# A change to a kernel

A Trainium2 kernel in raw Bass. Each change is traced through the code before it is run; then its result is given, and at the end why.

## The inputs

From the reference program:

~~~python
D_MODEL = 1024
BATCH = 1
SEQ = 512
DEPTH = 2
N_HEADS = 4
HEAD_DIM = D_MODEL // N_HEADS
BLOCK = 128
D_FF = 2816
N_EXPERTS = 8
TOP_K = 2
D_FF_EXPERT = D_FF // 4
PLE_DIM = 256
N_A = DEPTH // 2
N_B = DEPTH - N_A
N_DENSE = (DEPTH + 1) // 2
N_MOE = DEPTH // 2
DEEPNORM_ALPHA = (2.0 * DEPTH) ** 0.25
DEEPNORM_BETA = (8.0 * DEPTH) ** -0.25
FORGET_BIAS_INIT = 2.0
LN_EPS = 1e-5
kernel_name = "yoco_stickbreak_fox_moe_deepnorm"
_drawn_inputs = setup_inputs
def setup_inputs(seed: int = 0) -> dict:
    key = jax.random.key(seed)
    ks = jax.random.split(key, 20)
    d = D_MODEL
    f32 = jnp.float32
    sd = d ** -0.5
    beta = DEEPNORM_BETA
    nrm = lambda k, shape: jax.random.normal(k, shape, f32)
    x = nrm(ks[0], (BATCH, SEQ, d))
    p = nrm(ks[1], (DEPTH, BATCH, SEQ, PLE_DIM))
    qkv_col_scale = jnp.concatenate([jnp.ones((2 * d,), f32), jnp.full((d,), beta, f32)])
    a_w_qkv = nrm(ks[2], (N_A, d, 3 * d)) * sd * qkv_col_scale
    a_w_o = nrm(ks[3], (N_A, d, d)) * sd * beta
    kvf_col_scale = jnp.concatenate([jnp.ones((d,), f32), jnp.full((d,), beta, f32),
                                     jnp.ones((N_HEADS,), f32)])
    kvf_w = nrm(ks[4], (d, 2 * d + N_HEADS)) * sd * kvf_col_scale
    kvf_b_f = FORGET_BIAS_INIT + 0.1 * nrm(ks[5], (N_HEADS,))
    b_w_q = nrm(ks[6], (N_B, d, d)) * sd
    b_w_o = nrm(ks[7], (N_B, d, d)) * sd * beta
    ffn_w_gu = nrm(ks[8], (N_DENSE, d, 2 * D_FF)) * sd
    ffn_w_down = nrm(ks[9], (N_DENSE, D_FF, d)) * (D_FF ** -0.5) * beta
    moe_w_router = nrm(ks[10], (N_MOE, d, N_EXPERTS)) * sd
    moe_w_gu = nrm(ks[11], (N_MOE, N_EXPERTS, d, 2 * D_FF_EXPERT)) * sd
    moe_w_down = nrm(ks[12], (N_MOE, N_EXPERTS, D_FF_EXPERT, d)) * (D_FF_EXPERT ** -0.5) * beta
    ple_w_proj = nrm(ks[13], (DEPTH, PLE_DIM, d)) * (PLE_DIM ** -0.5) * beta
    ple_w_gate = nrm(ks[14], (DEPTH, d, d)) * sd
    ln_g = 1.0 + 0.02 * nrm(ks[15], (DEPTH, 2, d))
    ln_b = 0.02 * nrm(ks[16], (DEPTH, 2, d))
    return {"x": x, "p": p, "a_w_qkv": a_w_qkv, "a_w_o": a_w_o,
            "kvf_w": kvf_w, "kvf_b_f": kvf_b_f, "b_w_q": b_w_q, "b_w_o": b_w_o,
            "ffn_w_gu": ffn_w_gu, "ffn_w_down": ffn_w_down,
            "moe_w_router": moe_w_router, "moe_w_gu": moe_w_gu, "moe_w_down": moe_w_down,
            "ple_w_proj": ple_w_proj, "ple_w_gate": ple_w_gate,
            "ln_g": ln_g, "ln_b": ln_b}
def setup_inputs(seed=0):
    import zlib
    import numpy as np
    out = dict(_drawn_inputs(seed))
    spreads = {}
    factors = {'kvf_b_f': 64.0}
    for name, (base, spread) in spreads.items():
        noise = np.random.default_rng([zlib.crc32(name.encode()), seed]).standard_normal(out[name].shape)
        drawn = base * np.exp(spread * noise) if base else spread * noise
        out[name] = jnp.asarray(drawn.astype(out[name].dtype))
    for name, factor in factors.items():
        out[name] = (out[name] * factor).astype(out[name].dtype)
    return out
~~~

## The kernel

This version passes the check below. Parts that the changes do not touch are left out, as marked.

~~~python
from contextlib import ExitStack
import concourse.bass as bass
from concourse import mybir
F32 = mybir.dt.float32
R32 = mybir.dt.float32r
U32 = mybir.dt.uint32
I32 = mybir.dt.int32
ACT = mybir.ActivationFunctionType
ALU = mybir.AluOpType
AX = mybir.AxisListType
P = 128
SEQ = 512
D = 1024
KD = D // P
TT = SEQ // P
H = 4
DH = D // H
# ... lines 18 to 20 left out
NE = 8
# ... lines 22 to 33 left out
RAW = 4
SPLIT = 2
DEEP = 4
CH = 1536
# ... lines 38 to 40 left out
PHASES = [
# ... lines 42 to 44 left out
    ("proj1", 4, KP * 256), ("moe", NE * 12, 4 * FC[0]), ("gate1", 8, KD * P),
]
BASE, SIZE, COUNT, NEXT_SIZE = {}, {}, {}, {}
_at = 0
for _n, (_name, _count, _size) in enumerate(PHASES):
    BASE[_name], SIZE[_name], COUNT[_name] = _at, _size, _count
# ... lines 51 to 53 left out
assert all(b % RAW == 0 for b in BASE.values())
# ... lines 55 to 57 left out
def by_tiles(eng, count, body):
    with eng.If(count < 2):
        body(1)
    with eng.Else():
        with eng.If(count < 3):
            body(2)
        with eng.Else():
            body(4)
def experts(nc, eng):
    return nc.Fori(0, NE, engines=[eng.engine], hint_back_edge=True, head_slot={eng.engine: 0})
L0 = BASE["moe"]
SLOTS = 6
def slot_loads(e, c):
    return (L0 // RAW if c % SLOTS < RAW else 0) + 12 // SLOTS * e + c // SLOTS + 1
def low_count(e, c):
    return L0 + 12 * e + c + 1
# ... lines 74 to 77 left out
def share(t, n):
    return 1 if t < n - 1 else TT - n + 1
DRAINED, _n = {}, 0
for _name in ("q0", "k0", "v0", "o0", "gu", "down", "proj0", "gate0", "q1", "k1", "v1", "o1", "proj1", "turn", "gate1"):
# ... lines 82 to 90 left out
GATED = {"gu": 0, "gate0": KF, "gate1": KF + KD}
def ahead_of(name, j, q):
    if name in EARLY and isinstance(q, int) and RAW * q + j < BASE[name] + 2:
        return [j + 2] if j == 0 else []
    return [j + 1]
def quads(eng, name, step, peel=False, unrolled=False):
    first, rounds = BASE[name] // RAW, COUNT[name] // RAW
# ... lines 98 to 111 left out
def build(nc, x, p, a_w_qkv, a_w_o, kvf_w, kvf_b_f, b_w_q, b_w_o, ffn_w_gu, ffn_w_down,
          moe_w_router, moe_w_gu, moe_w_down, ple_w_proj, ple_w_gate, ln_g, ln_b, out):
    with ExitStack() as ctx:
        base = (nc.sbuf_base + 63) // 64 * 64
        place = [base]
        def at(name, shape, dt, offset):
            return nc.alloc_sbuf_tensor_at(name, shape, dt, offset=offset)
# ... lines 119 to 125 left out
        def sem(name):
            return ctx.enter_context(nc.semaphore(name))
# ... lines 128 to 131 left out
        raw = [sb(f"raw{i}", [P, CH]) for i in range(RAW)]
        w_hi = [sb(f"w_hi{i}", [P, CH], R32) for i in range(SPLIT)]
        w_lo = [sb(f"w_lo{i}", [P, CH], R32) for i in range(SPLIT)]
        ring = raw + [at(f"ring{i}", [P, CH], F32, base + 6 * i * 1024) for i in range(SLOTS - RAW)]
# ... lines 136 to 152 left out
        g_row = at("g_row", [P, D], F32, place[0])
        p_tok = sb("p_tok", [P, TT, PD])
        f_row = at("f_row", [H, SEQ], F32, place[0])
        b_row = at("b_row", [P, D], F32, place[0])
# ... lines 157 to 184 left out
        G = (place[0] + 63) // 64 * 64
        KB = 1024
        assert G + 96 * KB <= nc.sbuf_usable_end, (G, nc.sbuf_usable_end)
        x_tok = at("x_tok", [P, TT, D], F32, G)
# ... lines 189 to 193 left out
        v_hi = at("v_hi", [P, TT, D], R32, G + 64 * KB)
        v_lo = at("v_lo", [P, TT, D], R32, G + 80 * KB)
# ... lines 196 to 206 left out
        xg = at("xg", [P, TT, D], F32, G + 52 * KB)
        x_rows = at("x_rows", [P, TT, D], F32, G + 68 * KB)
        y_tok = at("y_tok", [P, TT, D], F32, G + 52 * KB)
# ... lines 210 to 218 left out
        lane_ids = at("lane_ids", [P, P], F32, G + 42 * KB)
        tile_ids = at("tile_ids", [P, SLOT_TILES], F32, G + 43 * KB)
        spare = at("spare", [P, 1], F32, G + 43 * KB + 256)
        logits_e = at("logits_e", [NE, SEQ], F32, G + 94 * KB)
        place_c = at("place_c", [P, SLOT_TILES], F32, G + 93 * KB + 256)
        past = [at(f"past{i}", [P, SLOT_TILES], F32, G + 93 * KB + 512 + 256 * i) for i in range(2)]
        w_hi += [at(f"w_hi{i}", [P, CH], R32, G + (68 + 12 * (i - SPLIT)) * KB) for i in range(SPLIT, DEEP)]
        w_lo += [at(f"w_lo{i}", [P, CH], R32, G + (74 + 12 * (i - SPLIT)) * KB) for i in range(SPLIT, DEEP)]
        y_one = at("y_one", [P, TT, D], F32, G + 16 * KB)
        y_two = at("y_two", [P, TT, D], F32, G + 32 * KB)
        row_stats = at("row_stats", [P, 5, TT], F32, G + 92 * KB + 672)
        proj_tok = at("proj_tok", [P, TT, D], F32, G)
# ... lines 231 to 237 stand in the diff
        gate_lo = w_lo + [at(f"gate_lo{i}", [P, 2 * 512], R32, raw_mem + 6 * i * KB) for i in range(RAW)]
        wt = at("wt", [P, 4, KD, SEQ], R32, G)
        narrow = [[at(f"narrow{h}_{i}", [P, TRI - SEQ], R32, G + 4 * h * KB + 16 * i * KB) for i in range(2)] for h in range(H)]
        wide = [[at(f"wide{h}_{i}", [P, SEQ], R32, G + 4 * h * KB + 32 * KB + 2 * i * KB) for i in range(2)] for h in range(H)]
        sp_narrow = [at(f"sp_narrow{h}", [P, TRI - SEQ], F32, G + 4 * h * KB + 48 * KB) for h in range(H)]
        tail = [raw_mem + (6 * i + 4) * KB for i in range(RAW + 2 * SPLIT)]
        t_side = at("t_side", [P, SEQ], R32, tail[0])
        s_all = at("s_all", [P, SEQ], F32, tail[1])
        log_f = at("log_f", [P, TT, P], F32, tail[2])
        w_f_hi = at("w_f_hi", [P, KD, H], R32, tail[1])
        w_f_lo = at("w_f_lo", [P, KD, H], R32, tail[1] + 4 * KD * H)
        turn_r = at("turn_r", [P, P], R32, tail[3])
# ... lines 250 to 254 left out
        x_dram = nc.dram_tensor("x_dram", (SEQ, D), F32, kind="Internal").ap()
        y_dram = nc.dram_tensor("y_dram", (2 * SEQ + P, D), F32, kind="Internal").ap()
        raw_loaded = [sem(f"raw_loaded{i}") for i in range(SLOTS)]
# ... lines 258 to 263 left out
        hi_ready = sem("hi_ready")
        lo_ready = sem("lo_ready")
# ... lines 266 to 342 left out
        indexed = sem("indexed")
        xg_loaded = sem("xg_loaded")
        first_turned = sem("first_turned")
        xg_turned = sem("xg_turned")
        xg_hi_ready = sem("xg_hi_ready")
        xg_ready = sem("xg_ready")
        silu_ready = sem("silu_ready")
        he_ready = sem("he_ready")
        he_turned = sem("he_turned")
        het_hi_ready = sem("het_hi_ready")
        het_ready = sem("het_ready")
        banks_out = sem("banks_out")
        rows_stored = sem("rows_stored")
# ... lines 356 to 362 stand in the diff
        first_added = sem("first_added")
        second_added = sem("second_added")
        centre_ready = sem("centre_ready")
        gained = sem("gained")
        spread_ready = sem("spread_ready")
        root_ready = sem("root_ready")
        scale_ready = sem("scale_ready")
        x3_ready = sem("x3_ready")
        x3_turned = sem("x3_turned")
        x3_hi = sem("x3_hi")
        x3_lo = sem("x3_lo")
        gate_done = sem("gate_done")
        sig_ready = sem("sig_ready")
# ... lines 376 to 379 left out
        def view(slot, k):
            return raw[slot][:, :].rearrange("p (k n) -> p k n", k=k)
        def flat(slot, k, n):
            return ring[slot][:, 0:k * n].rearrange("p (k n) -> p k n", k=k)
# ... lines 384 to 387 left out
        def _(sp_eng):
            def slot_free(q, j):
                sp_eng.wait_ge(lo_ready, 4 * q + j - RAW + 1)
            def from_cols(w, col0, k=KD, n=P):
                def step(q, i, j, last):
                    if not isinstance(q, int) or q > 0:
                        slot_free(q, j)
                    sp_eng.dma_start(flat(j, k, n), cols(w, col0 + (RAW * i + j) * n, n)).then_inc(raw_loaded[j], 16)
# ... lines 396 to 405 left out
            def v_step(w, col0):
                wv = w.rearrange("(g k p) n -> g p k n", p=P, g=2)
                def step(q, i, j, last):
                    slot_free(q, j)
                    sp_eng.dma_start(flat(j, 4, 256), wv[j % 2][:, :, bass.ds(col0 + (2 * i + j // 2) * 256, 256)]
                                     ).then_inc(raw_loaded[j], 16)
                return step
            def gu_step(q, i, j, last):
                slot_free(q, j)
                sp_eng.dma_start(flat(j, KD, P), cols(ffn_w_gu[0], (2 * i + j // 2) * P + (j % 2) * FF)
                                 ).then_inc(raw_loaded[j], 16)
            def down_step(q, i, j, last):
                wd = ffn_w_down[0].rearrange("(g k p) n -> g p k n", p=P, g=2)
                slot_free(q, j)
                sp_eng.dma_start(flat(j, KF // 2, P), wd[j % 2][:, :, bass.ds((2 * i + j // 2) * P, P)]
                                 ).then_inc(raw_loaded[j], 16)
            def load_small():
                sp_eng.dma_start(w_f[:, :, :], cols(kvf_w, 2 * D, H)).then_inc(small_loaded, 16)
# ... lines 424 to 434 left out
            quads(sp_eng, "k0", from_cols(a_w_qkv[0], D))
            quads(sp_eng, "v0", v_step(a_w_qkv[0], 2 * D))
# ... lines 437 to 444 left out
            quads(sp_eng, "v1", v_step(kvf_w, D))
# ... lines 446 to 448 left out
            q0 = BASE["moe"] // RAW
            sp_eng.wait_ge(turned, KD + 1 + 2 * KP)
            sp_eng.wait_ge(mean_done, 3)
            for row, w in ((g_row, ln_g), (b_row, ln_b)):
                sp_eng.dma_start(row[:, :], w.rearrange("l w d -> (l w) d")[3:4, :].to_broadcast([P, D])).then_inc(rows_loaded, 16)
            def raw_free(e, c):
                if c < RAW:
                    sp_eng.wait_ge(lo_ready, L0 - RAW + c + 1)
                elif c < SLOTS:
                    sp_eng.wait_ge(rows_copied, TT)
                e, c = (e, c - SLOTS) if c >= SLOTS else (e - 1, c + 12 - SLOTS)
                sp_eng.wait_ge(lo_ready, low_count(e, c))
            with experts(nc, sp_eng) as e:
                for c in range(8):
# ... lines 463 to 465 left out
                    raw_free(e, c)
                    sp_eng.dma_start(flat(c % SLOTS, 4, FC[half]), src.rearrange("e (k p) n -> p (e k) n", p=P)
                                     ).then_inc(raw_loaded[c % SLOTS], 16)
                for c in range(4):
                    full, r0, col = (3, 2)[c // 2], c // 2 * 3 * P, c % 2 * 512
                    raw_free(e, 8 + c)
                    src = moe_w_down[0][bass.ds(e, 1), r0:r0 + full * P, col:col + 512]
                    s = (8 + c) % SLOTS
                    sp_eng.dma_start(flat(s, 3, 512)[:, 0:full, :], src.rearrange("e (k p) n -> p (e k) n", p=P)
                                     ).then_inc(raw_loaded[s], 16)
                    if c >= 2:
                        src = moe_w_down[0][bass.ds(e, 1), (KE - 1) * P:FE, col:col + 512]
# ... lines 478 to 491 stand in the diff
                sp_eng.dma_start(y_one[:, t, :], y_dram[t * P:(t + 1) * P, :]).then_inc(y_first_loaded[t], 16)
# ... lines 493 to 501 stand in the diff
                    sp_eng.wait_ge(out_ready, 2 * t + h + 1)
                    sp_eng.dma_start(out.rearrange("b (t p) d -> (b p) t d", p=P)[:, t, f], y_one[:, t, f]).then_inc(out_stored, 16)
            sp_eng.wait_ge(out_stored, 16 * 2 * TT)
        @block.gpsimd
        def _(pool):
            fills = [(ident, 0.0), (ones, 1.0), (mean_f, 1.0 / D), (neg_incl_f, -1.0), (cum, 1.0), (keep, 1.0),
                     (floor_a, 0.0), (clip_b, 0.0)]
            for t, v in fills:
                last = pool.memset(t[:, :], v)
            last.then_inc(built, 1)
            pool.wait_ge(built, 1)
            cuts = [(ident, ALU.not_equal, 1.0, 1, -1),
# ... lines 514 to 538 left out
            def gather_rows(rows, count_e):
                def body(n):
                    for t in range(n):
                        pool.indirect_dma_start(
                            xg[:, t, :], None, x_dram,
                            bass.IndirectOffsetOnAxis(ap=rows[:, t:t + 1], axis=0)
                        ).then_inc(xg_loaded, 16 * share(t, n))
                by_tiles(pool, count_e, body)
# ... lines 547 to 550 left out
            def store_rows(e):
                def store(n):
                    for t in range(n):
                        pool.indirect_dma_start(y_dram, bass.IndirectOffsetOnAxis(ap=store_i[:, t:t + 1], axis=0),
                                                y_tok[:, t, :], None).then_inc(y_stored, 16 * share(t, n))
                pool.tensor_copy(store_i[:, :], place_i[:, bass.ds(TT * e, TT)]).then_inc(indexed, 1)
                pool.wait_ge(indexed, 2 * e + 2)
                pool.wait_ge(banks_out, 8 * e + 16)
                by_tiles(pool, pool.value_load(tiles_i[0:1, bass.ds(e, 1)], min_val=1, max_val=TT), store)
            gather_rows(token_i, first_count)
            pool.wait_ge(xg_turned, TT)
            gather(1, 1)
            with nc.Fori(0, NE - 1, engines=[pool.engine], hint_back_edge=True, head_slot={pool.engine: 0}) as e:
                store_rows(e)
                pool.wait_ge(y_stored, 16 * TT * e + 16 * TT)
# ... lines 566 to 576 stand in the diff
                pe.matmul(o, s_hi, m_hi, start=start, stop=False, skip_group_check=True)
                pe.matmul(o, s_hi, m_lo, start=False, stop=False, skip_group_check=True)
                return pe.matmul(o, s_lo, m_hi, start=False, stop=stop, skip_group_check=True)
            def weights(q, j):
                pe.wait_ge(lo_ready, 4 * q + j + 1)
            def gate_weights(c):
                pe.wait_ge(lo_ready, low_count(NE, c))
            def expert_weights(e, c):
                pe.wait_ge(lo_ready, low_count(e, c))
            def free_of(value):
                if not isinstance(value, int) or value > 0:
                    pe.wait_ge(drained, value)
            def tiles(name, m_hi, m_lo, ahead=0, slots=SPLIT, arriving=None, between={}, mixed_before=None):
                def step(q, i, j, last):
# ... lines 591 to 617 left out
                    elif j == 0:
# ... lines 619 to 629 left out
            def value_chunk(l, c):
                weights(BASE[VALUES[l]] // RAW + c // RAW, c % RAW)
# ... lines 632 to 675 left out
            def embed_rows(j):
# ... lines 677 to 680 left out
                weights(BASE["proj1"] // RAW, j)
# ... lines 682 to 876 left out
            def count(e):
                return pe.value_load(tiles_i[0:1, bass.ds(e, 1)], min_val=1, max_val=TT)
            def turn_tile(t):
                for k in range(KD):
                    mm = pe.transpose(bank[6 - t % 2 * 2 + k // 4][:, k % 4 * P:(k % 4 + 1) * P],
                                      xg[:, t, k * P:(k + 1) * P], ident[:, :])
                return mm
            def turn_first(e):
                pe.wait_ge(xg_loaded, 16 * TT * e + 16 * TT)
                turn_tile(0).then_inc(first_turned, 1)
            def turn_x(e, count_e):
                def body(n):
                    pe.wait_ge(first_turned, e + 1)
                    pe.nop().then_inc(xg_turned, share(0, n))
                    for t in range(1, n):
                        if t >= 2:
                            pe.wait_ge(xg_ready, TT * e + t - 1)
                        turn_tile(t).then_inc(xg_turned, share(t, n))
                by_tiles(pe, count_e, body)
            q0 = BASE["moe"] // RAW
# ... lines 897 to 912 left out
            def turn_hidden(e, half, n):
                for t in range(n):
# ... lines 915 to 918 left out
                    mm.then_inc(he_turned, share(t, n))
            def expert(e):
                here, after = count(e), count(e + 1)
                def body(n):
                    for c in range(8):
                        expert_weights(e, c)
                        if c == 0:
                            pe.wait_ge(xg_ready, TT * e + TT)
# ... lines 927 to 949 left out
                            mm = second_half(t, 1, n)
                        mm.then_inc(chunk_done, 1)
                    if n > 2:
                        pe.wait_ge(het_ready, 8 * e + 2 * TT)
                    turn_first(e + 1)
                    pe.wait_ge(het_ready, 8 * e + 2 * TT)
                    turn_x(e + 1, after)
                    for c in range(2 if n <= 2 else 1, 4):
                        expert_weights(e, 8 + c)
                        if c == 1:
                            pe.wait_ge(xg_ready, TT * e + 2 * TT)
                        for t in range(n):
                            mm = second_half(t, c, n)
# ... lines 963 to 970 stand in the diff
            pe.wait_ge(banks_out, 8 + 8 * NE)
            def turn_x3(t):
                for h in range(2):
                    if t >= 2:
                        pe.wait_ge(x3_lo, 2 * (t - 2) + h + 1)
                    pe.wait_ge(x3_ready, 2 * t + h + 1)
                    for k in range(4):
                        mm = pe.transpose(bank[4 + t % 2 * 2 + h][:, k * P:(k + 1) * P],
                                          y_two[:, t, (4 * h + k) * P:(4 * h + k + 1) * P], ident[:, :])
                    mm.then_inc(x3_turned, 1)
            pe.wait_ge(xg_ready, TT * NE + TT)
            turn_x3(0)
            for t in range(TT):
                for h in range(2):
# ... lines 985 to 994 stand in the diff
                            pe.wait_ge(x3_lo, 2 * t + c // 2 + 1)
                        for kk in range(2):
                            w, k = slice(kk * 512, (kk + 1) * 512), 2 * c + kk
                            mm = mm3(bank[t % 2 * 2 + h][:, :], turned3_hi[t % 2][:, k, :], turned3_lo[t % 2][:, k, :],
                                     gate_hi[4 * h + c][:, w], gate_lo[4 * h + c][:, w], k == 0, k == KD - 1)
                    mm.then_inc(gate_done, 1)
        @block.scalar
        def _(act):
            def split_hi(q, j, n, last64=None):
                act.wait_ge(raw_loaded[j], 16 * (q + 1))
                if not isinstance(q, int) or 4 * q + j >= SPLIT:
                    act.wait_ge(chunk_done, 4 * q + j - 1)
                if last64 is None:
                    act.copy(w_hi[j % 2][:, 0:n], raw[j][:, 0:n]).then_inc(hi_ready, 1)
                else:
                    act.wait_ge(last_loaded[j // 2], last64)
                    act.copy(w_hi[j % 2][:, 0:1024], raw[j][:, 0:1024])
                    act.copy(w_hi[j % 2][0:FE_LAST, 1024:1536], raw[j][0:FE_LAST, 1024:1536]).then_inc(hi_ready, 1)
            def second_early(name):
                split_hi(BASE[name] // RAW, 1, SIZE[name])
            def ahead(name, q, j, last):
                n = NEXT_SIZE[name] if last else SIZE[name]
                for c in ahead_of(name, j, q) if n else []:
                    split_hi(q + c // RAW, c % RAW, n)
            def deep_ahead(q, i, j):
                if 4 * i + j + DEEP - 1 < COUNT["gate1"]:
                    c = 4 * q + j + DEEP - 1
                    act.wait_ge(raw_loaded[c % RAW], 16 * (c // RAW + 1))
                    act.wait_ge(chunk_done, c + 1 - DEEP)
                    act.copy(w_hi[c % DEEP][:, 0:SIZE["gate1"]], raw[c % RAW][:, 0:SIZE["gate1"]]).then_inc(hi_ready, 1)
# ... lines 1025 to 1032 left out
            def split_value(l, c):
                c += BASE[VALUES[l]]
                split_hi(c // RAW, c % RAW, KD * P)
            def value_hi(l, g):
                for b in range(2):
                    if b:
                        act.wait_ge(chunk_done, BASE[VALUES[l]] + 2 * g + 2)
                    else:
                        act.wait_ge(v_half, H * l + g + 1)
                    act.copy(v_hi[:, 2 * b:2 * b + 2, g * 256:(g + 1) * 256],
# ... lines 1043 to 1049 left out
            def project_out(j):
                act.wait_ge(chunk_done, BASE["proj0"] + j + 1)
                for s in range(2):
                    op = act.copy(proj[:, 2 * j + s, :], bank[PROJ_BANKS[0][j] + s][:, :])
# ... lines 1054 to 1064 left out
            def norm(n):
# ... lines 1066 to 1072 left out
                q_proj = BASE["proj0"] // RAW
# ... lines 1074 to 1077 left out
                if n == 2:
                    ahead("proj1", BASE["proj1"] // RAW, 0, False)
# ... lines 1080 to 1102 left out
            def turned_p(layer):
                for k in range(KP):
                    act.wait_ge(turned, KD + 1 + KP * layer + k + 1)
                    act.copy(pt_hi[layer][:, k, :], bank[6 + k][:, :]).then_inc(turned_hi, 1)
            def embedded_hi(k):
                act.wait_ge(embedded, k + 1)
                act.copy(x_hi[:, k, :], x_exact[:, k, :]).then_inc(affine, 1)
# ... lines 1110 to 1127 left out
            for k in range(KD):
                act.wait_ge(turned, k + 1)
                act.copy(x_hi[:, k, :], bank[4 + k % 4][:, :]).then_inc(turned_hi, 1)
                if k in (1, 3):
                    split_hi(0, k // 2, SIZE["q0"])
            tiles_hi("q0", q_hi, SCALE)
            tiles_hi("k0", k_hi)
            def mix_high(l, h):
                act.wait_ge(mixed, KD * l + DT * (h + 1))
                for d in range(DT):
                    act.copy(q_hi[:, DT * h + d, :], bank[6 + d][:, :]).then_inc(mix_hi, 1)
            act.preload_act_table_set("natural_log_exp_and_others")
            for h in range(H):
# ... lines 1141 to 1156 left out
                act.copy(narrow[h][0][:, :], sp_narrow[h][:, :]).then_inc(sp_hi_ready, 1)
                act.wait_ge(sp_ready, 2 * h + 2)
                act.copy(wide[h][0][:, :], sp_wide[:, :]).then_inc(sp_hi_ready, 1)
# ... lines 1160 to 1170 left out
            def gu_step(q, i, j, last):
# ... lines 1172 to 1182 left out
                act.copy(h_hi[:, m, :], h_tmp[j // 2][:, :]).then_inc(out_hi, 2)
# ... lines 1184 to 1202 left out
            def turned_b(h, m):
                act.wait_ge(w_turned, TT * h + m + 1)
                src = bank[m][:, 0:WB[m]].rearrange("p (n t) -> p n t", t=P)
                act.copy(wt[:, 0:m + 1, DT * h, m * P:(m + 1) * P], src).then_inc(wt_hi_ready, 1)
# ... lines 1207 to 1222 left out
            q_proj = BASE["proj1"] // RAW
            def rows_out(j):
                act.wait_ge(chunk_done, BASE["proj1"] + j + 1)
                for s in range(2):
                    op = act.copy(proj_tok[:, 2 * s:2 * s + 2, j * 256:(j + 1) * 256],
# ... lines 1228 to 1231 left out
            for t in range(TT):
                act.wait_ge(rows_turned, t + 1)
                act.copy(x_rows[:, t, 0:512], bank[ROW_BANKS[t]][:, :])
                act.copy(x_rows[:, t, 512:1024], bank[ROW_BANKS[t] + 1][:, :]).then_inc(rows_copied, 1)
# ... lines 1236 to 1246 left out
            q0 = BASE["moe"] // RAW
            act.wait_ge(tiles_ready, 1)
            def count(e):
                return act.value_load(tiles_i[0:1, bass.ds(e, 1)], min_val=1, max_val=TT)
            def x_high(e, count_e):
                def body(n):
                    for t in range(n):
                        if t:
                            act.wait_ge(xg_turned, TT * e + t + 1)
                        else:
                            act.wait_ge(first_turned, e + 1)
                        for b in range(2):
                            op = act.copy(x_hi[:, 4 * b:4 * b + 4, t * P:(t + 1) * P],
                                                bank[6 - t % 2 * 2 + b][:, :].rearrange("p (k t) -> p k t", t=P))
                        op.then_inc(xg_hi_ready, share(t, n))
                by_tiles(act, count_e, body)
            def deep_hi(e, c):
                e, c = (e, c) if c < 12 else (e + 1, c - 12)
                j, s = c % DEEP, ring[c % SLOTS]
                act.wait_ge(raw_loaded[c % SLOTS], 16 * slot_loads(e, c))
                act.wait_ge(chunk_done, L0 + 12 * e + c + 1 - DEEP)
                n = 4 * FC[c // 4] if c < 8 else (1536, 1024)[(c - 8) // 2]
                op = act.copy(w_hi[j][:, 0:n], s[:, 0:n])
                if c in (10, 11):
                    act.wait_ge(last_loaded[c - 10], 16 * e + 16)
                    op = act.copy(w_hi[j][0:FE_LAST, 1024:1536], s[0:FE_LAST, 1024:1536])
                op.then_inc(hi_ready, 1)
            def hidden_hi(e, half, n):
                for t in range(n):
                    act.wait_ge(he_turned, 8 * e + half * TT + t + 1)
                    act.copy(het_hi[:, 3 * half:3 * half + 3, t * P:(t + 1) * P],
                             bank[hidden_bank(half, t, n)][:, 0:3 * P].rearrange("p (k t) -> p k t", t=P)
                             ).then_inc(het_hi_ready, share(t, n))
            def until_turned(e, count_e):
                def body(n):
                    for c in range(10):
                        deep_hi(e, c + DEEP - 1)
                        if c in (1, 5):
                            half = c // 4
                            act.wait_ge(chunk_done, 4 * q0 + 12 * e + c + 1)
                            for t in range(n):
                                act.activation(he[:, t, half * FC[0]:half * FC[0] + FC[half]],
                                               bank[t][:, 0:FC[half]], ACT.Silu).then_inc(silu_ready, share(t, n))
                        if c in (5 if n <= 2 else 4, 8):
                            hidden_hi(e, c // 8, n)
                by_tiles(act, count_e, body)
            def second_product(e, count_e):
                def body(n):
                    for c in range(2, 4):
                        deep_hi(e, 8 + c + DEEP - 1)
                        act.wait_ge(chunk_done, 4 * q0 + 12 * e + 8 + c + 1)
                        for t in range(n):
                            act.copy(y_tok[:, t, c % 2 * 512:(c % 2 + 1) * 512],
                                     bank[out_bank(c % 2, t, n)][:, :]).then_inc(banks_out, share(t, n))
                by_tiles(act, count_e, body)
            act.wait_ge(rows_stored, 16 * TT)
            act.wait_ge(chunk_done, 4 * q0)
            deep_hi(0, 1)
            act.activation(x_back[0][:, :], x_rows[:, 0, :], ACT.Copy, scale=ALPHA).then_inc(x_scaled, 1)
            x_high(0, count(0))
            act.wait_ge(x_scaled, 1)
            deep_hi(0, 2)
            act.nop().then_inc(banks_out, 8)
            act.preload_act_table_set("silu_and_others")
            with experts(nc, act) as e:
                here, after = count(e), count(e + 1)
                until_turned(e, here)
# ... lines 1314 to 1326 stand in the diff
                               accum_out=row_stats[:, 2, t:t + 1]).then_inc(spread_ready, 1)
                act.wait_ge(spread_ready, t + 1)
                act.activation(row_stats[:, 3, t:t + 1], row_stats[:, 2, t:t + 1], ACT.Sqrt, bias=eps[:, 0:1], scale=1.0 / D
                               ).then_inc(root_ready, 1)
            def turned3_high(t):
                for h in range(2):
                    act.wait_ge(x3_turned, 2 * t + h + 1)
                    if t >= 2:
                        act.wait_ge(gate_done, 2 * (t - 1))
                    act.copy(turned3_hi[t % 2][:, 4 * h:4 * h + 4, :],
                             bank[4 + t % 2 * 2 + h][:, :].rearrange("p (k t) -> p k t", t=P)).then_inc(x3_hi, 1)
            def sigmoid(t):
                for h in range(2):
                    act.wait_ge(gate_done, 2 * t + h + 1)
                    act.activation(x_back[t][:, h * 512:(h + 1) * 512], bank[t % 2 * 2 + h][:, :], ACT.Sigmoid
                                   ).then_inc(sig_ready, 1)
            def scale_x(t):
# ... lines 1344 to 1354 stand in the diff
            spread(1)
            scale_x(2)
            turned3_high(1)
            spread(2)
            sigmoid(0)
            scale_x(3)
            turned3_high(2)
            spread(3)
            sigmoid(1)
            turned3_high(3)
            sigmoid(2)
            sigmoid(3)
        @block.vector
        def _(dve):
            def minus(dst, a, b):
                return dve.tensor_tensor(dst, a, b, ALU.subtract)
            def split_lo(q, j, n, last64=False):
                dve.wait_ge(hi_ready, 4 * q + j + 1)
                if last64:
                    minus(w_lo[j % 2][:, 0:1024], raw[j][:, 0:1024], w_hi[j % 2][:, 0:1024].bitcast(F32))
                    minus(w_lo[j % 2][0:FE_LAST, 1024:1536], raw[j][0:FE_LAST, 1024:1536],
                          w_hi[j % 2][0:FE_LAST, 1024:1536].bitcast(F32)).then_inc(lo_ready, 1)
                else:
                    minus(w_lo[j % 2][:, 0:n], raw[j][:, 0:n], w_hi[j % 2][:, 0:n].bitcast(F32)).then_inc(lo_ready, 1)
            def second_early(name):
                split_lo(BASE[name] // RAW, 1, SIZE[name])
            def ahead(name, q, j, last):
                n = NEXT_SIZE[name] if last else SIZE[name]
                for c in ahead_of(name, j, q) if n else []:
                    split_lo(q + c // RAW, c % RAW, n)
            def deep_ahead(q, i, j):
                if 4 * i + j + DEEP - 1 < COUNT["gate1"]:
                    c, n = 4 * q + j + DEEP - 1, SIZE["gate1"]
                    dve.wait_ge(hi_ready, c + 1)
                    minus(w_lo[c % DEEP][:, 0:n], raw[c % RAW][:, 0:n], w_hi[c % DEEP][:, 0:n].bitcast(F32)
                          ).then_inc(lo_ready, 1)
            def low(dst, psum, hi, scale=1.0):
                return dve.scalar_tensor_tensor(out=dst, in0=psum, scalar=scale, in1=hi.bitcast(F32),
                                                op0=ALU.mult, op1=ALU.subtract)
# ... lines 1394 to 1401 left out
            def split_value(l, c):
                c += BASE[VALUES[l]]
# ... lines 1404 to 1416 left out
            def add_residual(n, k, psum):
# ... lines 1418 to 1424 left out
                return dve.nop()
            def residual(name, n):
                def step(q, i, j, last):
# ... lines 1428 to 1433 left out
                    elif j % 2:
# ... lines 1435 to 1438 left out
            def norm(n):
                dve.wait_ge(mean_done, n + 1)
                for k in range(KD):
                    minus(x_exact[:, k, :], x_exact[:, k, :], bank[4][:, :]).then_inc(centred, 1)
                q_proj = BASE["proj0"] // RAW
# ... lines 1444 to 1447 left out
                if n == 2:
                    ahead("proj1", BASE["proj1"] // RAW, 0, False)
# ... lines 1450 to 1458 left out
                def low_tile(k):
                    if n != 2:
                        dve.wait_ge(shifted, KD * n + k + 1)
                        dve.scalar_tensor_tensor(out=x_lo[:, k, :], in0=x_exact[:, k, :],
                                                 scalar=ln_cols[:, 32 + n * KD + k:33 + n * KD + k],
                                                 in1=x_hi[:, k, :].bitcast(F32), op0=ALU.add, op1=ALU.subtract
# ... lines 1465 to 1481 left out
            def embedded_lo(k):
                dve.wait_ge(affine, KD + k + 1)
                minus(x_lo[:, k, :], x_exact[:, k, :], x_hi[:, k, :].bitcast(F32)).then_inc(x_ready, 1)
# ... lines 1485 to 1514 left out
            for k in range(KD):
                dve.wait_ge(turned_hi, k + 1)
                low(x_lo[:, k, :], bank[4 + k % 4][:, :], x_hi[:, k, :]).then_inc(turned_lo, 1)
                if k == 3:
                    split_lo(0, 1, SIZE["q0"])
                dve.tensor_copy(x_exact[:, k, :], bank[4 + k % 4][:, :]).then_inc(turned_out, 1)
                if k == 0:
                    split_lo(0, 0, SIZE["q0"])
# ... lines 1523 to 1533 left out
            for h in range(H):
# ... lines 1535 to 1544 left out
                for g, (part, full) in enumerate(((narrow[h], sp_narrow[h]), (wide[h], sp_wide))):
                    dve.wait_ge(sp_hi_ready, 2 * h + g + 1)
                    minus(part[1][:, :], full[:, :], part[0][:, :].bitcast(F32)).then_inc(sp_lo_ready, 1)
                if h:
                    mix_low(h - 1)
                for g, (part, lo, hi) in enumerate(((narrow[h], SEQ, TRI), (wide[h], 0, SEQ))):
# ... lines 1551 to 1555 left out
                    minus(part[1][:, :], ln_a[:, lo:hi], part[0][:, :].bitcast(F32)).then_inc(a_lo_ready, 1)
# ... lines 1557 to 1562 left out
            def gu_step(q, i, j, last):
# ... lines 1564 to 1570 left out
                minus(h_lo[:, m, :], t[:, :], h_hi[:, m, :].bitcast(F32)).then_inc(drained, 2)
# ... lines 1572 to 1578 left out
            minus(w_f_lo[:, :, :], w_f[:, :, :], w_f_hi[:, :, :].bitcast(F32)).then_inc(f_split, 1)
# ... lines 1580 to 1583 left out
            def gate_sums():
# ... lines 1585 to 1594 left out
                dve.nop().then_inc(side_step, 1)
                mask(clip_b)
            def gate_lows():
# ... lines 1598 to 1602 left out
                for g in range(4):
                    op = minus(log_f[:, :, 32 * g:32 * g + H], f_pre[:, :, :], f_abs[:, :, :])
                op.then_inc(f_step, 1)
            def sides():
# ... lines 1607 to 1612 left out
                dve.tensor_tensor(s_all[96:128, :], s_side[0][96:128, :].bitcast(F32), c[96:128, :], ALU.subtract)
# ... lines 1614 to 1653 left out
            q_proj = BASE["proj1"] // RAW
# ... lines 1655 to 1665 left out
            minus(g_diff[:, :], top[:, :, 1], top[:, :, 0]).then_inc(route_step, 1)
# ... lines 1667 to 1707 left out
            dve.scalar_tensor_tensor(out=place_d[:, :, :], in0=place_f[:, :, :], scalar=-2.0 * SEQ, in1=part_f[0][:, :, :],
                                     op0=ALU.add, op1=ALU.subtract).then_inc(split_step, 1)
# ... lines 1710 to 1738 left out
            q0 = BASE["moe"] // RAW
            for t in range(TT):
                dve.memset(he[:, t, FE:], 0.0)
            def count(e):
                return dve.value_load(tiles_i[0:1, bass.ds(e, 1)], min_val=1, max_val=TT)
            def x_low(e, count_e):
                def body(n):
                    for t in range(n):
# ... lines 1747 to 1751 left out
                        op.then_inc(xg_ready, share(t, n))
                by_tiles(dve, count_e, body)
            def deep_lo(e, c):
                e, c = (e, c) if c < 12 else (e + 1, c - 12)
                j, s = c % DEEP, ring[c % SLOTS]
                dve.wait_ge(hi_ready, L0 + 12 * e + c + 1)
                n = 4 * FC[c // 4] if c < 8 else (1536, 1024)[(c - 8) // 2]
                op = minus(w_lo[j][:, 0:n], s[:, 0:n], w_hi[j][:, 0:n].bitcast(F32))
                if c in (10, 11):
                    op = minus(w_lo[j][0:FE_LAST, 1024:1536], s[0:FE_LAST, 1024:1536],
                               w_hi[j][0:FE_LAST, 1024:1536].bitcast(F32))
                op.then_inc(lo_ready, 1)
            def turned_lo_parts(e, half, n):
                for t in range(n):
                    k, s = slice(3 * half, 3 * half + 3), slice(t * P, (t + 1) * P)
                    dve.wait_ge(het_hi_ready, 8 * e + half * TT + t + 1)
                    low(het_lo[:, k, s], bank[hidden_bank(half, t, n)][:, 0:3 * P].rearrange("p (k t) -> p k t", t=P), het_hi[:, k, s]
                        ).then_inc(het_ready, share(t, n))
            def until_turned(e, count_e):
                def body(n):
                    for c in range(9):
                        deep_lo(e, c + DEEP - 1)
                        if c in (3, 7):
                            half = c // 4
                            dve.wait_ge(chunk_done, 4 * q0 + 12 * e + c + 1)
                            for t in range(n):
                                o = he[:, t, half * FC[0]:half * FC[0] + FC[half]]
                                dve.wait_ge(silu_ready, 8 * e + half * TT + t + 1)
                                dve.tensor_tensor(o, o, bank[4 + t][:, 0:FC[half]], ALU.mult).then_inc(he_ready, share(t, n))
                        if c in (5 if n <= 2 else 4, 8):
                            turned_lo_parts(e, c // 8, n)
                by_tiles(dve, count_e, body)
            deep_lo(0, 1)
            x_low(0, count(0))
            deep_lo(0, 2)
            with experts(nc, dve) as e:
                here, after = count(e), count(e + 1)
                until_turned(e, here)
                x_low(e + 1, after)
                for c in (12, 13, 14):
                    deep_lo(e, c)
# ... lines 1793 to 1799 stand in the diff
                dve.scalar_tensor_tensor(out=y_one[:, t, :], in0=y_one[:, t, :], scalar=g_one[:, t:t + 1],
                                         in1=x_back[t][:, :], op0=ALU.mult, op1=ALU.add).then_inc(first_added, 1)
                dve.wait_ge(first_added, t + 1)
                dve.wait_ge(y_loaded[t], 16)
                dve.scalar_tensor_tensor(out=y_two[:, t, :], in0=y_two[:, t, :], scalar=g_two[:, t:t + 1],
                                         in1=y_one[:, t, :], op0=ALU.mult, op1=ALU.add, accum_out=row_stats[:, 0, t:t + 1]
                                         ).then_inc(second_added, 1)
                dve.wait_ge(second_added, t + 1)
                dve.tensor_scalar(row_stats[:, 1, t:t + 1], row_stats[:, 0, t:t + 1], -1.0 / D, None, ALU.mult
                                  ).then_inc(centre_ready, 1)
            def gain(t):
                dve.wait_ge(centre_ready, t + 1)
                dve.scalar_tensor_tensor(out=y_one[:, t, :], in0=y_two[:, t, :], scalar=row_stats[:, 1, t:t + 1],
# ... lines 1813 to 1819 left out
                    f = slice(h * 512, (h + 1) * 512)
                    dve.scalar_tensor_tensor(out=y_two[:, t, f], in0=y_one[:, t, f], scalar=row_stats[:, 4, t:t + 1],
                                             in1=b_row[:, f], op0=ALU.mult, op1=ALU.add).then_inc(x3_ready, 1)
            def turned3_low(t):
                for h in range(2):
                    dve.wait_ge(x3_hi, 2 * t + h + 1)
                    low(turned3_lo[t % 2][:, 4 * h:4 * h + 4, :], bank[4 + t % 2 * 2 + h][:, :].rearrange("p (k t) -> p k t", t=P),
                        turned3_hi[t % 2][:, 4 * h:4 * h + 4, :]).then_inc(x3_lo, 1)
            def output(t):
                for h in range(2):
                    f = slice(h * 512, (h + 1) * 512)
                    dve.wait_ge(sig_ready, 2 * t + h + 1)
                    dve.tensor_tensor(y_one[:, t, f], x_back[t][:, f], proj_tok[:, t, f], ALU.mult).then_inc(gate_scaled, 1)
# ... lines 1833 to 1848 stand in the diff
            finish_norm(2)
            output(0)
            combine(3)
            turned3_low(2)
            gain(3)
            finish_norm(3)
            output(1)
            turned3_low(3)
            output(2)
            output(3)
_INS = ["x", "p", "a_w_qkv", "a_w_o", "kvf_w", "kvf_b_f", "b_w_q", "b_w_o", "ffn_w_gu", "ffn_w_down",
        "moe_w_router", "moe_w_gu", "moe_w_down", "ple_w_proj", "ple_w_gate", "ln_g", "ln_b"]
def kernel(**inputs):
# ... lines 1862 to 1870 left out
    args.append(nc.dram_tensor("result", (1, SEQ, D), F32, kind="ExternalOutput").ap())
    build(nc, *args)
    return run_bass_kernel_spmd(nc, [arrays], core_ids=[0]).results[0]["result"]
~~~

## The check

Each version is built for the chip and then run in the instruction-level simulator with its race detector on. The run must end, and the outputs must be finite and agree with the reference within bounds. A version can fail by a data race, a semaphore race, a deadlock, NaN or inf, wrong values, a read of memory that it has not written, or a refusal by the build. The simulator fills memory that was never written with NaN and refuses most reads of bytes that still belong to an earlier tile. The race detector takes semaphore waits and drains, with what follows from them, as order. Queue order serves between TensorE's matmuls and transposes, except in the row-tile case below; on another engine it does not order a compute instruction's write after an earlier compute instruction's read, whatever the distance. It also counts as data races, when nothing orders them, two engines on one PSUM bank and 32-partition quadrant, reads included; two matmuls from different row tiles of one tiling mode into one bank and quadrant; and two Pool instructions in which different Q7 cores both read or both write the same 16 partitions, the cores being counted from each operand's start partition. A wait on an engine's compute instruction covers its earlier compute instructions. Most reads of SBUF or PSUM bytes last written under another tensor's name are refused, padding included.

## Change 1, to the kernel above

~~~diff
--- before.py
+++ after.py
@@ -231,7 +231,7 @@
         x_mem = base
         lo_mem = work0 + 16 * KB
         raw_mem = work0 + 32 * KB
-        x_back = [at(f"x_back{t}", [P, D], F32, x_mem + (t + TT - 1) % TT * 4 * KB) for t in range(TT)]
+        x_back = [at(f"x_back{t}", [P, D], F32, G + (48 + 4 * t) * KB if t else x_mem + 12 * KB) for t in range(TT)]
         turned3_hi = [at(f"turned3_hi{i}", [P, KD, P], R32, work0 + 4 * i * KB) for i in range(2)]
         turned3_lo = [at(f"turned3_lo{i}", [P, KD, P], R32, work0 + (8 + 4 * i) * KB) for i in range(2)]
         gate_hi = w_hi + [at(f"gate_hi{i}", [P, 2 * 512], R32, lo_mem + 4 * i * KB) for i in range(RAW)]
@@ -356,7 +356,6 @@
         y_stored = sem("y_stored")
         y_loaded = [sem(f"y_loaded{t}") for t in range(4)]
         x_returned = [sem(f"x_returned{t}") for t in range(4)]
-        rest_ready = sem("rest_ready")
         y_first_loaded = [sem(f"y_first_loaded{t}") for t in range(4)]
         rows_loaded = sem("rows_loaded")
         x_scaled = sem("x_scaled")
@@ -478,14 +477,16 @@
                         sp_eng.dma_start(ring[s][0:FE_LAST, 1024:1536], src.rearrange("e p n -> (e p) n")
                                          ).then_inc(last_loaded[c - 2], 16)
             def load_gate(c):
-                if c < RAW:
+                if c < SLOTS:
                     raw_free(NE, c)
                 else:
                     sp_eng.wait_ge(lo_ready, low_count(NE, c - RAW))
+                s = c if c < SLOTS else c - RAW
                 rows = ple_w_gate[1][2 * P * (c % RAW):2 * P * (c % RAW + 1), c // RAW * 512:(c // RAW + 1) * 512]
-                sp_eng.dma_start(flat(c % RAW, 2, 512), rows.rearrange("(k p) n -> p k n", p=P)).then_inc(raw_loaded[c % RAW], 16)
-            for c in range(RAW):
+                sp_eng.dma_start(flat(s, 2, 512), rows.rearrange("(k p) n -> p k n", p=P)).then_inc(raw_loaded[s], 16)
+            for c in range(SLOTS):
                 load_gate(c)
+            sp_eng.wait_ge(xg_turned, TT * NE + TT)
             sp_eng.wait_ge(rows_stored, 16 * TT)
             sp_eng.wait_ge(y_stored, 16 * TT * NE)
             for t in range(TT):
@@ -493,9 +494,9 @@
                 sp_eng.dma_start(y_two[:, t, :], y_dram[SEQ + t * P:SEQ + (t + 1) * P, :]).then_inc(y_loaded[t], 16)
                 if t:
                     sp_eng.dma_start(x_back[t][:, :], x_dram[t * P:(t + 1) * P, :]).then_inc(x_returned[t], 16)
-                if t < 2:
-                    load_gate(RAW + 2 * t)
-                    load_gate(RAW + 2 * t + 1)
+                if t == 0:
+                    load_gate(6)
+                    load_gate(7)
             for t in range(TT):
                 for h in range(2):
                     f = slice(h * 512, (h + 1) * 512)
@@ -566,11 +567,6 @@
                 pool.wait_ge(xg_turned, TT * e + 2 * TT)
                 gather(e + 2, 2 * e + 3)
             store_rows(NE - 1)
-            for c in (6, 7):
-                n = SIZE["gate1"]
-                pool.wait_ge(hi_ready, BASE["gate1"] + c + 1)
-                pool.tensor_tensor(gate_lo[c][:, 0:n], raw[c % RAW][:, 0:n], gate_hi[c][:, 0:n].bitcast(F32), ALU.subtract
-                                   ).then_inc(rest_ready, 1)
         @block.tensor
         def _(pe):
             def mm3(o, s_hi, s_lo, m_hi, m_lo, start, stop):
@@ -963,8 +959,19 @@
                         mm.then_inc(chunk_done, 1)
                 by_tiles(pe, here, body)
             pe.wait_ge(list_ready, 1)
-            turn_first(0)
-            turn_x(0, count(0))
+            def turn_all(n):
+                for t in range(n):
+                    if t == 0:
+                        pe.wait_ge(xg_loaded, 16 * TT)
+                    if t >= 2:
+                        pe.wait_ge(xg_ready, t - 1)
+                    mm = turn_tile(t)
+                    if t == 0:
+                        mm.then_inc(first_turned, 1)
+                        pe.nop().then_inc(xg_turned, share(0, n))
+                    else:
+                        mm.then_inc(xg_turned, share(t, n))
+            by_tiles(pe, count(0), turn_all)
             pe.wait_ge(projected, 4)
             with experts(nc, pe) as e:
                 expert(e)
@@ -985,10 +992,8 @@
                     if t >= 2:
                         pe.wait_ge(sig_ready, 2 * (t - 2) + h + 1)
                     for c in range(4):
-                        if t == 0 and 4 * h + c < 6:
+                        if t == 0:
                             gate_weights(4 * h + c)
-                        elif t == 0:
-                            pe.wait_ge(rest_ready, 4 * h + c - 5)
                         if h == 1 and c == 3 and t + 1 < TT:
                             turn_x3(t + 1)
                         if h == 0 and c % 2 == 0:
@@ -1314,13 +1319,13 @@
                 x_high(e + 1, after)
                 second_product(e, here)
             def gate_high(c):
-                j, n = c % RAW, SIZE["gate1"]
-                act.wait_ge(raw_loaded[j], 16 * (L0 // RAW + 12 // SLOTS * NE + c // RAW + 1))
+                s, n = c if c < SLOTS else c - RAW, SIZE["gate1"]
+                act.wait_ge(raw_loaded[s], 16 * ((L0 // RAW if s < RAW else 0) + 12 // SLOTS * NE + (1 if c < SLOTS else 2)))
                 if c == RAW - 1:
                     act.wait_ge(chunk_done, BASE["gate1"])
                 else:
                     act.wait_ge(xg_ready, TT * NE + TT)
-                act.copy(gate_hi[c][:, 0:n], raw[j][:, 0:n]).then_inc(hi_ready, 1)
+                act.copy(gate_hi[c][:, 0:n], ring[s][:, 0:n]).then_inc(hi_ready, 1)
             def spread(t):
                 act.wait_ge(centre_ready, t + 1)
                 act.activation(x_back[t][:, :], y_two[:, t, :], ACT.Square, bias=row_stats[:, 1, t:t + 1],
@@ -1344,11 +1349,11 @@
                 act.wait_ge(x_returned[t], 16)
                 act.activation(x_back[t][:, :], x_back[t][:, :], ACT.Copy, scale=ALPHA).then_inc(x_scaled, 1)
             gate_high(3)
+            gate_high(4)
+            gate_high(5)
             act.preload_act_table_set("sqrt_and_others")
             spread(0)
             turned3_high(0)
-            gate_high(4)
-            gate_high(5)
             scale_x(1)
             gate_high(6)
             gate_high(7)
@@ -1793,7 +1798,7 @@
             def gate_low(c):
                 n = SIZE["gate1"]
                 dve.wait_ge(hi_ready, BASE["gate1"] + c + 1)
-                minus(gate_lo[c][:, 0:n], raw[c % RAW][:, 0:n], gate_hi[c][:, 0:n].bitcast(F32)).then_inc(lo_ready, 1)
+                minus(gate_lo[c][:, 0:n], ring[c if c < SLOTS else c - RAW][:, 0:n], gate_hi[c][:, 0:n].bitcast(F32)).then_inc(lo_ready, 1)
             def combine(t):
                 dve.wait_ge(y_first_loaded[t], 16)
                 dve.wait_ge(x_scaled, t + 1)
@@ -1833,16 +1838,18 @@
                     dve.wait_ge(gate_scaled, 2 * t + h + 1)
                     dve.tensor_tensor(y_one[:, t, f], y_one[:, t, f], y_two[:, t, f], ALU.add).then_inc(out_ready, 1)
             gate_low(3)
+            gate_low(4)
+            gate_low(5)
             dve.wait_ge(rows_loaded, 32)
             combine(0)
             gain(0)
             finish_norm(0)
             turned3_low(0)
-            gate_low(4)
-            gate_low(5)
             combine(1)
+            gate_low(6)
             gain(1)
             finish_norm(1)
+            gate_low(7)
             combine(2)
             turned3_low(1)
             gain(2)
~~~

### Trace

1. The hunks in the diff's order.
- `x_back[1..3]` move from `base` + 0/4/8 KB to `G` + 52/56/60 KB; `x_back[0]` stays at `base` + 12 KB.
- `rest_ready` goes.
- `load_gate`: gate chunks 4 and 5 go to ring slots 4 and 5, chunks 6 and 7 to slots 2 and 3. Six loads come first, then a new wait on `xg_turned`.
- Loads 6 and 7 follow the t=0 loads.
- Pool's subtraction of chunks 6 and 7 goes.
- PE's first turn becomes `turn_all`, with one branch over n.
- PE waits `gate_weights` for all eight chunks at t=0.
- ACT's `gate_high` reads `ring[s]` with new counts; chunks 4 and 5 move up.
- DVE's `gate_low` reads the ring; chunks 4 and 5 move before `combine(0)`, and 6 and 7 are added.

2. `x_back` placement. Each tile is 4 KB, so the three cover `G` + 52 to 64 KB, inside `xg` and `y_tok` (both `G` + 52 to 68 KB). Can the return DMA overwrite live bytes? SP first waits `y_stored` at 16·4·8 = 512, the whole total, so every `y_tok` store has finished. Pool issued the last store after `banks_out` 8·7+16 = 72, so ACT's `y_tok` copies are covered. SP also waits `xg_turned` at 36, the final count, which covers PE's last reads of `xg`. ACT's `scale_x` reads bytes written by the DMA under the name `x_back`, after `x_returned[t]`. Closed.

3. Load counts. Slot 4 receives chunks 4 and 10 of each expert: 16 loads, then the gate load, 17 in all. ACT waits 16·(0 + 2·8 + 1) = 272, which matches. Slot 2 has L0/4 + 16 loads, then gate chunk 2 (+1) and chunk 6 (+2); the wait uses 2 for chunk 6. It matches.

4. Slot reuse by SP. `raw_free(8, 4)` becomes `low_count(7, 10)`, and chunk 10 was the last in slot 4. `raw_free(8, 5)` gives `low_count(7, 11)` = L0+96. Chunks 6 and 7 wait for `low_count(8, 2)` and `low_count(8, 3)`, that is, for the split of the gate chunk that stands in slot 2 or 3. The loads themselves are ordered.

5. Where does the early `gate_low(4)` write? `gate_lo[4]` is `gate_lo0` at `raw_mem + 0`, and `gate_lo[5]` is at `raw_mem + 6 KB`. The `raw` buffers are [P, 1536] F32, 6 KB each. `tail` takes offset 4 KB of each of `RAW + 2 * SPLIT` six-KB buffers from `raw_mem`, so `raw_mem` is the start of `raw[0]`, followed by the other `raw` buffers and the splits. The lines just before `raw` is allocated are left out, but this sizing fits only that layout. Thus `gate_lo[4]` is the first 4 KB of `raw[0]`, and `gate_lo[5]` that of `raw[1]`. Before the change chunk 4 was itself loaded into `raw[0]` and subtracted in place.

6. Who last read `raw[0]`? In the last trip, e=7, DVE runs `for c in (12, 13, 14): deep_lo(e, c)`. `deep_lo(7, 12)` becomes (8, 0), with `s = ring[0]` = `raw[0]`, and reads `s[:, 0:n]`, including gate chunk 0. It then increments `lo_ready` to L0+97. `deep_lo(7, 13)` reads `raw[1]` and makes it L0+98; 14 reads `raw[2]` and makes it L0+99. ACT's reads of those slots in `deep_hi` are ordered, since DVE waited `hi_ready` for each. DVE's own reads are the question.

7. Does anything bring L0+97 back to DVE before `gate_low(4)` writes? DVE waits only `hi_ready` at `BASE["gate1"] + 4`, then + 5.
- ACT's `gate_high(3)` waits `raw_loaded[3]` and `chunk_done` L0+96. SP's load 3 waited for `low_count(7, 9)`. PE's chunk 11 of expert 7 waits `lo_ready` L0+96, made by `deep_lo(7, 11)`, before `x_low(8)` and before the three reads.
- ACT's `gate_high(4)` waits `raw_loaded[4]`, whose load waited for `low_count(7, 10)` = L0+95, and `xg_ready` TT·NE+TT = 36, made by `x_low(e + 1, after)`, which stands before `deep_lo(7, 12)` in DVE's stream.
- ACT's `deep_hi(7, 12..14)` wait for `raw_loaded` and `chunk_done` values up to L0+95, none of which need L0+97.
No printed chain covers the reads at L0+97 and L0+98. In the earlier kernel, load 4 waited for `low_count(8, 0)` = L0+97 and so closed exactly this; that edge is gone.

8. Could DVE's queue order stand in? The check says that, outside TensorE, queue order does not order a write after an earlier read, whatever the distance. The two subtractions between (`deep_lo` 13 and 14) and `gate_low(3)` therefore give no order. The Trainium skill describes a pipeline flush between Vector operations but warns that it is not a visibility fence. So `gate_low(4)`'s write to `raw[0]` is unordered with the read in `deep_lo(7, 12)`, and `gate_low(5)`'s write to `raw[1]` with that in `deep_lo(7, 13)`. This occurs whatever the data, since these lines stand outside `by_tiles`.

9. `gate_low(6)` and `gate_low(7)`. Both work in place on `raw[2]` and `raw[3]`. Load 6 waits L0+99 and load 7 waits L0+100; ACT waits for these loads, and DVE for ACT. Ordered.

10. `turn_all`. Old `turn_x` held `pe.wait_ge(first_turned, e + 1)` before `pe.nop().then_inc(xg_turned, share(0, n))`; the new body has no such wait. For n=1, `share(0, 1)` = 4, so the nop alone meets Pool's `pool.wait_ge(xg_turned, TT)`, after which `gather(1, 1)` writes `xg`. The Trainium skill (PSUM page) states that a nop's increment can fire while the matmul before it is still in flight, so the gather may overwrite `xg[:, 0, :]` under the transpose. For n=2 the sum is 1 + 3, and for n=4 it is 1+1+1+1; the last increment is then on a real transpose and covers tile 0. This hazard depends on expert 0's count, and on whether the detector credits the nop with PE's earlier work. It is possible, not certain.

11. PE's `value_load` of `tiles_i` now follows `list_ready`, where it used to follow the `xg_loaded` wait too. The lines that raise `list_ready` are left out, so nothing is concluded.

12. ACT's early `gate_high(4)` and `gate_high(5)` write `lo_mem`. ACT has already waited `chunk_done` L0+96 in `gate_high(3)`, and waits `xg_ready` 36. The expert matmuls and the last `x_low` are over. Closed.

13. Deadlock. Load 7 needs L0+100 from `gate_low(3)`, which needs only load 3 and chunk 11. `gate_low(6)` needs `gate_high(6)`, behind `scale_x(1)`, which needs the x return at t=1. SP issues that after loads 6 and 7, with no cycle. `gate_low(7)` follows `finish_norm(1)`, for which ACT's `spread(1)` comes after `gate_high(7)`; that needs neither `gate_low(6)` nor `gate_low(7)`. PE's wait for chunk 7 comes before `turn_x3(1)`, and DVE reaches `turned3_low(1)` only after `gate_low(7)`. No cycle.

14. Weighing. The moved `x_back`, the load counts and the progress all hold. Step 10 is possible and comes earlier in the run if n=1. Step 8 is independent of data and schedule: DVE's writes to the bytes of `raw[0]` and `raw[1]` have no wait after its own reads there. Both are data races, so the forecast is a data race; the remaining doubt is the left-out placement lines.

Verdict before the run: it fails with a data race (chance of passing: 12 in 100).

### Result

The version failed with a data race.

~~~text
RaceCondition: Single-core race (core 0)
WRITE(xg_135) without proper synchronization with prior op READ(xg_135) which is PE instruction #4570, but this WRITE is only synchronized with PE instructions through #4518. The current op is SDMA packets on SWDGE queue 0 (qPoolDynamic) engines 0,1,2,3,4,5,6,7,8,9,10,11,12,13,14,15 (#1 on engine 0).
Prior Instruction I-4696 :  PE Matmult out=[dt.float32@bank6_set+384:[[512, 128], [1, 128]]] in=[dt.float32@ident_62_set:[[128, 128], [1, 128]], dt.float32@xg_135_set+384:[[4096, 128], [1, 128]]] start_tensor_calc=True stop_tensor_calc=True is_transpose=True tile_size=(128, 128) tile_position=(0, 0) 
Current Instruction I-757 :  PL DMACopy out=[dt.float32@xg_135_set:[[4096, 128], [1, 1024]]] in=[dt.float32@x_dram_set:[[1024, 512], [1, 1024]], dt.int32@gather_i_144_set:[[4, 128], [1, 1]], R[Pool_last_index_755]] queue=qPoolDynamic mode=Copy oob_is_err=True cce_op=AluOpType.bypass single_packet=False ant_dge_precooked=False  update:S[xg_loaded]+=16
~~~

## Trying a fix

Step 10: the write is Pool's `gather(1, 1)`; the read, PE #4570, is tile 0's transpose at `xg` +384. The nop's `xg_turned` increment vouches only through PE #4518; its `first_turned` wait must return. Step 8's missing wait on DVE is mended too.

~~~diff
--- before.py
+++ after.py
@@ -969,4 +969,5 @@
                     if t == 0:
                         mm.then_inc(first_turned, 1)
+                        pe.wait_ge(first_turned, 1)
                         pe.nop().then_inc(xg_turned, share(0, n))
                     else:
@@ -1838,4 +1839,5 @@
                     dve.wait_ge(gate_scaled, 2 * t + h + 1)
                     dve.tensor_tensor(y_one[:, t, f], y_one[:, t, f], y_two[:, t, f], ALU.add).then_inc(out_ready, 1)
+            dve.wait_ge(lo_ready, low_count(NE, 2))
             gate_low(3)
             gate_low(4)
~~~

The nop now follows the completed transposes of tile 0. On DVE, `low_count(NE, 2)` is L0+99, made by its own `deep_lo(7, 14)`, so the reads of `raw[0]` and `raw[1]` precede the writes of chunks 4 and 5. Both counts are already issued by the waiting engine, so no cycle arises, and no count or space changes. What remains is a third fault in left-out lines, such as the placement around `G` + 52 KB, likely sound. Chance of passing: 84 in 100.

The patched version passed the check.

The pass confirms that the wait ahead of the nop closes the reported race. The added DVE wait was not run alone, so step 8 stays unproven; the patched version was not run on a chip. The patch cures the fault and keeps the whole change. On DVE, `low_count(NE, 2)` covers one read more than chunks 4 and 5 need.

## Why change 1 failed

The rule is on the Trainium skill's PSUM page: a nop is a sequencer instruction, and its increment can fire while an earlier matmul is in flight. Before the change, `pe.wait_ge(first_turned, e + 1)` in `turn_x` held the nop until the tile's last transpose had completed. By the same page a chip could be harmed too: the gather could overwrite rows being transposed.

The trace in hindsight. Step 10 described the reported race, down to the dropped wait and the count of 4, yet step 14 ranked it below the `gate_low(4)` and `gate_low(5)` writes.

The first result settles step 10's doubt: the detector does not credit the nop with PE's earlier work, and expert 0 likely had one tile.

Steps 5 to 8 were never run alone, and step 5 rested on left-out placement lines. The patched version waits for L0+99 before `gate_low(3)`, so that hazard is closed in it if it was there. By the check's rule on queue order step 8 is likely, but no run proves it.

To carry over. When a wait ahead of a nop that carries a semaphore increment disappears, check for every trip count whether that increment can complete another engine's wait while engine work before the nop, which that wait is meant to cover, is still in flight.
